# A change to a kernel

A Trainium2 kernel in raw Bass. Each change is traced through the code before it is run; then its result is given, and at the end why.

## The inputs

From the reference program:

~~~python
D_MODEL = 1024
BATCH = 1
SEQ = 256
DEPTH = 1
HEAD_DIM = 64
DA_HEADS = 4
DA_QK = DA_HEADS * 2 * HEAD_DIM
DA_V = DA_HEADS * 2 * HEAD_DIM
NA_HEADS = 8
NA_W = NA_HEADS * HEAD_DIM
GRID_W = 64
NA_ROWS = 8
NA_COLS = 16
Q_BLOCK = 128
D_FF = int(math.ceil(8 * D_MODEL / 3 / 256) * 256)
IN_COLS = 2 * DA_QK + DA_V + 3 * NA_W + 2 * D_MODEL
EPS = 1e-6
NEG = -1e30
MLA_HEADS = 8
MLA_NOPE_DIM = 64
MLA_ROPE_DIM = 32
MLA_QK_DIM = MLA_NOPE_DIM + MLA_ROPE_DIM
MLA_V_DIM = 64
MLA_WIDTH = MLA_HEADS * MLA_V_DIM
MLA_Q_RANK = 384
MLA_KV_RANK = 256
ROPE_THETA = 10000.0
GLA_HEADS = 4
GLA_DV = D_MODEL // 2
GLA_DK = GLA_DV // 2
GLA_HEAD_K = GLA_DK // GLA_HEADS
GLA_HEAD_V = GLA_DV // GLA_HEADS
GLA_GATE_RANK = 16
GLA_GATE_TAU = 16.0
GLA_CHUNK = 64
D_FF_2 = -(-8 * D_MODEL // (3 * 256)) * 256
NORM_EPS = 1e-6
IN_SIZES = (MLA_Q_RANK, MLA_KV_RANK, MLA_ROPE_DIM,
            GLA_DK, GLA_DK, GLA_DV, GLA_GATE_RANK, GLA_DV,
            D_MODEL, D_MODEL)
def setup_inputs(seed=0):
    out = dict(first_inputs(seed))
    for name, value in second_inputs(seed + 1).items():
        if name != "x":
            out[name + "_2"] = value
    return out
def setup_inputs(seed=0):
    import zlib
    import numpy as np
    out = dict(_drawn_inputs(seed))
    spreads = {}
    factors = {'subln_w': 3.056,
     'rpb': 2.714,
     'post_mix_w': 2.982,
     'pre_ffn_w': 3.124,
     'post_ffn_w': 4.538,
     'ln_mix_2': 6.456,
     'mla_norm_cq_2': 8.0,
     'mla_norm_ckv_2': 8.0,
     'gla_b_gate_2': 6.942,
     'gla_norm_2': 8.0,
     'ln_ffn_2': 16.566,
     'final_norm_2': 8.075}
    for name, (base, spread) in spreads.items():
        noise = np.random.default_rng([zlib.crc32(name.encode()), seed]).standard_normal(out[name].shape)
        drawn = base * np.exp(spread * noise) if base else spread * noise
        out[name] = __import__('jax').numpy.asarray(drawn.astype(out[name].dtype))
    for name, factor in factors.items():
        out[name] = (out[name] * factor).astype(out[name].dtype)
    return out
~~~

## The kernel

This version passes the check below. Parts that the changes do not touch are left out, as marked.

~~~python
import math
from contextlib import ExitStack
import concourse.bass as bass
from concourse import mybir
F32 = mybir.dt.float32
F32R = mybir.dt.float32r
BF16 = mybir.dt.bfloat16
I32 = mybir.dt.int32
U32 = mybir.dt.uint32
ALU = mybir.AluOpType
ACT = mybir.ActivationFunctionType
AX = mybir.AxisListType
P = 128
SEQ = 256
TOKS = SEQ // P
D = 1024
KD = D // P
# ... lines 18 to 22 left out
DA_HEADS, NA_HEADS, HD = 4, 8, 64
# ... lines 24 to 26 left out
MLA_H, NOPE, ROPE, MLA_QK, MLA_V = 8, 64, 32, 96, 64
Q_RANK, KV_RANK = 384, 256
GLA_H, GLA_DK, GLA_DV, GLA_CHUNK = 4, 64, 128, 64
LEVELS = (32, 16, 8, 4, 2, 1)
GAIN_COLS = {"pre_mix_w": (0, 8), "pre_ffn_w": (8, 8), "ln_mix_2": (16, 8), "ln_ffn_2": (24, 8),
# ... lines 32 to 37 stand in the diff
    ("v_a_q_b", ("w_in",), KD, ((0, 1024, 512, 0), (0, 1536, 512, 512))),
    ("k_b_v_b", ("w_in",), KD, ((0, 2048, 512, 0), (0, 2560, 512, 512))),
# ... lines 40 to 62 left out
SC = {s[0]: s for s in SUPER}
# ... lines 64 to 93 left out
    name, kt = UNITS[u]
# ... lines 95 to 97 left out
    name, kt = UNITS[u]
# ... lines 99 to 105 left out
def timeline(last=None):
    out = []
    def do(*step):
        return ("do",) + step
# ... lines 110 to 122 left out
    def run(name, sizes, after={}, halves=False):
        first, n = 0, SC[name][2]
        for size in sizes:
            for t in range(TOKS):
                kts = range(first, first + size)
# ... lines 128 to 145 left out
        after = {(1, 1): [do("ffn_turn", f"{up}5", 1)]}
# ... lines 147 to 167 left out
    for i in range(8):
# ... lines 169 to 175 left out
        q[e + 3] += [do("pv", "da", i), do("da_out", i)]
        if i % 4 == 3:
            q[e + 4].append(do("da_norm", i // 4))
# ... lines 179 to 189 stand in the diff
    mm("k_b_v_b", 4, q[0:8], 1, 2)
    mm("gate_a", 4, q[8:16], 1, 2)
# ... lines 192 to 200 left out
    run("gla_qk", [4, 4], {(0, 0): [do("latent_turn", 0)], (0, 2): [do("gate_lr_turn", 1)],
                           (1, 0): [do("latent_turn", 1)], (1, 2): [do("decay_logits")],
                           (1, 7): [do("decay_sums")]})
# ... lines 204 to 216 stand in the diff
    mm("gla_v_og", 4, g[0:8], 1, 2)
    run("uq", [3])
# ... lines 219 to 221 left out
    m[0] = [do("mla_turn", 0), do("gla_heads", 1)]
    m[1] = [do("mla_turn", 1)]
    m[2] = [do("turn_y", "gla", 0)]
# ... lines 225 to 234 stand in the diff
    run("mla_o", [4], {(1, 2): [do("norm_turn", "merged2", 0)]})
    run("out2", [4, 4], {(0, 2): [do("norm_turn", "merged2", 1)], (1, 5): [do("norm_turn", "ffn2", 0)]})
    ffn("up2", "down2", "ffn2", None)
    return out
def program(nc, known, last, ins, out):
    marks, counts, sems = {}, {}, {}
    steps = timeline(last)
    ctx = ExitStack()
    with ctx:
        def tick(name, key=None, by=1):
            if name not in sems:
                sems[name] = ctx.enter_context(nc.semaphore(name))
            counts[name] = counts.get(name, 0) + by
            marks[name, key] = counts[name]
            return sems[name], by
        def at(name, key=None):
            if name not in sems:
                sems[name] = ctx.enter_context(nc.semaphore(name))
            return sems[name], known.get((name, key), 1) if known else 1
        def last_of(name):
            return sems[name], counts[name]
        def sb(name, shape, dtype=F32, scope=ctx):
# ... lines 257 to 260 left out
        lo = sb("weights_low", [P, RING, 1024], F32R)
        row = sb("row", [P, TOKS, D])
        hT = [sb("h_high", [P, KD, SEQ], F32R), sb("h_low", [P, KD, SEQ], F32R)]
        yT = [sb("y_high", [P, KD, SEQ], F32R), sb("y_low", [P, KD, SEQ], F32R)]
        gain = sb("gain", [P, D])
        ident = sb("ident", [P, P])
# ... lines 267 to 269 left out
        after = sb("sum_after", [P, P])
        lmask = sb("level_mask", [P, 7, GLA_CHUNK])
# ... lines 272 to 283 left out
        def sb1(name, shape, dtype=F32):
# ... lines 285 to 300 left out
        with ExitStack() as s:
            gqk = sb("gla_qk", [P, TOKS, 512], F32, s)
            gv = sb("gla_v", [P, TOKS, 512], F32, s)
            gqT = sb("gla_q_T", [P, 2, SEQ], F32, s)
            gkT = sb("gla_k_T", [P, 2, SEQ], F32, s)
# ... lines 306 to 309 left out
            ED = sb("level_decay", [P, 2, SEQ], F32, s)
            QE = sb("level_decay_2", [P, 2, SEQ], F32, s)
            gz, EDs = QE, (ED, QE, gl)
            AC = sb("gla_attn_parts", [P, 2, 4, GLA_CHUNK], F32, s)
# ... lines 314 to 337 left out
        acc = ctx.enter_context(nc.psum_tensor("acc", [P, 4, 512], F32))
        aux = [ctx.enter_context(nc.psum_tensor(f"aux{i}", [P, 512], F32)) for i in range(4)]
# ... lines 340 to 343 left out
        def stat(key, n=1):
            if key not in cols:
                cols[key] = free_col[0]
                free_col[0] += n
                assert free_col[0] <= 256
            return stats[:, cols[key]:cols[key] + n]
# ... lines 350 to 402 left out
        def att_q(kind, hb, i):
            qt, n = divmod(i, 4)
# ... lines 405 to 408 left out
        def att_k(kind, hb, i):
            qt, n = divmod(i, 4)
# ... lines 411 to 413 left out
        def att_keys(kind, i):
            return (i // 4 + 1) * P if kind == "mla" else SEQ
        bank_of, busy_until = {}, [-1] * 4
# ... lines 417 to 420 left out
        for i, st in enumerate(steps):
            if st[0] != "do":
                continue
            kind, *a = st[1:]
# ... lines 425 to 431 stand in the diff
                for e in range(2):
                    key = (a[0], 2 * a[1] + e)
                    bank_of[key] = min(range(4), key=lambda n: busy_until[n])
# ... lines 435 to 446 left out
        probs = {"da": T1, "na": T1, "mla": T2}
        probs_T = {"da": PT1, "na": PT1, "mla": PT2}
        block = ctx.enter_context(nc.Block())
        @block.sync
        def _(sp):
# ... lines 452 to 459 left out
            def weights(u):
                name = UNITS[u][0]
                slot = u % RING
# ... lines 463 to 466 left out
                for m, kt, c, w, d in loads(u):
                    src = dram[SC[name][1][m]][0, kt * P:(kt + n) * P, c:c + w].rearrange("(j p) c -> p j c", p=P)
                    dst = tile[:, :, d:d + w]
                    if n == 1:
                        dst, src = dst[:, 0, :], src[:, 0, :]
# ... lines 472 to 488 left out
            flat = gates1.rearrange("p g t d -> p (g t d)")
            for r in range(2):
                src = bass.AP(tensor=dram["rpb"].tensor,
# ... lines 492 to 522 left out
        def _(act):
# ... lines 524 to 632 left out
            GAIN = {"ffn": ("down", "post_ffn_w"), "mix2": ("final", "final_norm_2")}
            def step(kind, *a):
# ... lines 635 to 645 left out
                elif kind == "norm_turn":
# ... lines 647 to 652 left out
                    if t == TOKS - 1 and tag in GAIN:
                        key, src = GAIN[tag]
                        src = ins[src]
                        src = src if len(src.shape) == 2 else src.rearrange("(a n) -> a n", a=1)
# ... lines 657 to 675 left out
                elif kind == "score":
                    kind, i = a
                    n = att_keys(kind, i)
                    T = probs[kind]
                    act.wait_ge(*at("logits", (kind, i)))
                    for hb in range(2):
# ... lines 682 to 685 left out
                        j.then_inc(*tick("probs", (kind, i)))
                elif kind == "turn_p":
                    kind, i = a
                    act.wait_ge(*at("turned", ("p", kind, i)))
                    if i >= 2:
                        act.wait_ge(*at("pv_done", (kind, i - 2)))
                    w = {"da": 1, "na": 2, "mla": 2}[kind]
                    n = att_keys(kind, i)
                    nc.scalar.activation(
                        probs_T[kind][:, i % 2, 0:w * 256].rearrange("p (h n) -> p h n", h=w)[:, :, 0:n],
                        aux[bank_of[kind, i]][:, 0:w * 256].rearrange("p (h n) -> p h n", h=w)[:, :, 0:n], ACT.Copy)\
                        .then_inc(*tick("turned_out", ("p", kind, i)))
                elif kind == "da_out":
                    i, = a
                    qt, n = divmod(i, 4)
                    act.wait_ge(*at("pv_done", ("da", i)))
                    nc.scalar.activation(row[:, qt, 512 + n * P:512 + n * P + P], aux[bank_of["da", i]][:, 0:P],
                                         ACT.Copy).then_inc(*tick("act", ("da_out", i)))
                    if i >= 2:
                        act.wait_ge(*at("sumsq", ("da_head", i - 2)))
                    junk = lam_in[:, 2 * (i % 2):2 * (i % 2) + 2, :].rearrange("p a b -> p (a b)")
                    nc.scalar.activation(junk, aux[bank_of["da", i]][:, 0:P], ACT.Square,
                                         accum_out=stat(("ss", ("da", qt)), 4)[:, n:n + 1])\
# ... lines 709 to 714 stand in the diff
                elif kind == "ffn_turn":
                    name, t = a
# ... lines 717 to 724 left out
                elif kind == "gla_qk_turn":
                    t, = a
                    act.wait_ge(*at("turned", ("gla_qk", t)))
# ... lines 728 to 731 left out
                    i.then_inc(*tick("turned_out", ("gla_qk", t)))
                elif kind == "gate_lr_turn":
                    t, = a
                    act.wait_ge(*at("turned", ("lr", t)))
                    nc.scalar.activation(lrT[:, t * P:(t + 1) * P], aux[2 + t][0:16, 0:P], ACT.Copy)\
                        .then_inc(*tick("turned_out", ("lr", t)))
# ... lines 738 to 743 left out
                elif kind == "decay_sums":
                    act.wait_ge(*at("gla_done", "sums"))
# ... lines 746 to 749 left out
                elif kind == "decay_q":
                    act.wait_ge(*at("act", "bT"))
                    act.wait_ge(*at("pool", "attn_zero"))
# ... lines 753 to 759 left out
                elif kind == "gla_decay":
                    n, = a
                    e = EDs[n % 3]
# ... lines 763 to 769 stand in the diff
                            nc.scalar.activation(AT[s, :, :, hb, c, :].rearrange("p t f i -> p (t f) i"),
                                                 AC[s, hb, :, :], ACT.Copy).then_inc(*tick("act", "attn_blocks"))
                elif kind == "gla_output":
                    t, = a
                    act.wait_ge(*at("gla_done", ("out", t)))
# ... lines 775 to 778 left out
                elif kind == "mla_turn":
                    t, = a
                    for b in range(4):
                        act.wait_ge(*at("turned", ("mla", t, b)))
                        dst = (qmT, kmT)[b // 2]
                        nc.scalar.activation(dst[:, 4 * (b % 2):4 * (b % 2) + 4, t * P:(t + 1) * P],
                                             aux[b][0:MLA_QK, :].rearrange("p (k s) -> p k s", k=4), ACT.Copy)\
                            .then_inc(*tick("turned_out", ("mla", t, b)))
            def load_gains(name):
                c, n = GAIN_COLS[name]
                src = ins[name].rearrange("a (n p) -> (a n) p", p=P)
                act.dma_start(grow[c:c + n, :], src).then_inc(
# ... lines 791 to 812 left out
        def _(pe):
            reader = {}
# ... lines 815 to 823 left out
            def fill_zeros(n):
                for _ in range(n):
                    nc.tensor.matmul(aux[2][:, 0:P], row[:, 0, 0:P], row[:, 0, 0:P], start=True, stop=True)
            def into(bank):
                if bank in reader:
                    pe.wait_ge(*at(*reader[bank]))
            def turn(key, bank, tiles, read):
                into(bank)
                for n, src in enumerate(tiles):
                    w = src.shape[-1]
                    i = nc.tensor.transpose(aux[bank][0:w, n * P:(n + 1) * P], src, ident[:, :])
                i.then_inc(*tick("turned", key))
                reader[bank] = read
            def slices(ap, n):
                return [ap[:, k * P:(k + 1) * P] for k in range(n)]
# ... lines 839 to 842 left out
            def product(name, t, kt, half_):
# ... lines 844 to 846 left out
                kts = SC[name][2]
                tag = OPERAND_READY.get(name)
                late_low = None
                if kt == 0:
# ... lines 851 to 857 stand in the diff
                if kt == 4 and tag in NORMED:
                    pe.wait_ge(*at("turned_low", (tag, t, 1)))
                if name in ("down", "down2") and kt % 4 == 0:
                    pe.wait_ge(*at("turned_low", (name.replace("down", "up") + str(kt // 4), t)))
# ... lines 862 to 864 left out
                sl = slice(t * P, (t + 1) * P)
                if late_low and name != "qk_a":
                    passes = ((xh, hi), (xh, lo), (xl, hi))
# ... lines 868 to 874 stand in the diff
                    if late_low and lhs is xl:
                        pe.wait_ge(*at(*late_low))
                    if half_ is not None:
# ... lines 878 to 907 left out
            def step(kind, *a):
                if kind == "norm_turn":
                    tag, t, *part = a
                    src = row if tag.startswith("merged") else x
                    for b in part or range(2):
                        if tag == "mix":
                            pe.wait_ge(*at(f"x_loaded{t}_{b}"))
                        elif tag.startswith("merged"):
# ... lines 916 to 921 stand in the diff
                    into(2)
                    fill(a[0])
# ... lines 924 to 929 left out
                elif kind == "qk_a_turn":
                    t, = a
                    pe.wait_ge(*at("acc_act", ("qk_a", t)))
                    for b, r in ((0, ("vec", ("q_a", t))), (1, ("turned_out", ("k_a", t)))):
                        turn(("qk_a", t, b), 2 * t + b, slices(row[:, t, 512 * b:512 * b + 512], 4), r)
                elif kind in ("q_b_turn", "k_b_turn"):
                    t, = a
                    pe.wait_ge(*at("acc_act", ("v_a_q_b" if kind == "q_b_turn" else "k_b_v_b", t)))
                    turn((kind[:3], t), bank_of[kind[:3], t], slices(row[:, t, 0:512], 4),
                         ("turned_out", (kind[:3], t)))
                elif kind == "pair":
                    kind, j = a
                    if j == 0:
                        if kind == "da":
                            pe.wait_ge(*at("vec", ("q_a", 1)))
                            pe.wait_ge(*at("turned_out", ("k_a", 1)))
# ... lines 946 to 959 left out
                elif kind == "score":
# ... lines 961 to 963 left out
                    if i == 0:
                        pe.wait_ge(*at("turned_out", ("mla", 1, 3)))
                    bank = bank_of[kind, i]
# ... lines 967 to 972 left out
                    reader[bank] = ("logits", (kind, i))
# ... lines 974 to 980 stand in the diff
                        for kt in range(att_keys(kind, i) // P):
                            m = nc.tensor.transpose(aux[bank][:, hb * 256 + kt * P:hb * 256 + (kt + 1) * P],
                                                    T[:, i % 2, hb * 256 + kt * P:hb * 256 + (kt + 1) * P],
                                                    ident[:, :])
                    m.then_inc(*tick("turned", ("p", kind, i)))
                    reader[bank] = ("turned_out", ("p", kind, i))
                elif kind == "pv":
                    kind, i = a
                    qt, n = divmod(i, 4)
                    pe.wait_ge(*at("turned_out", ("p", kind, i)))
                    if i == 0:
                        v, s = {"da": (va, ("acc_vec", ("v_a_q_b", 1))), "na": (vb, ("acc_vec", ("k_b_v_b", 1))),
                                "mla": (vm, ("acc_vec", ("ukv", 1)))}[kind]
                        pe.wait_ge(*at(*s))
# ... lines 995 to 1010 stand in the diff
                           "na": row[:, t, 512:1024]}[kind]
                    pe.wait_ge(*at("vec", ("y", kind, t)))
                    turn(("y", kind, t), bank_of["y", kind, t], slices(src, 4), ("turned_low", ("y", kind, t)))
# ... lines 1014 to 1024 left out
                elif kind == "gla_qk_turn":
                    t, = a
                    pe.wait_ge(*at("acc_act", ("gla_qk", t)))
# ... lines 1028 to 1032 left out
                elif kind == "decay_logits":
                    into(0)
                    pe.wait_ge(*at("small2_loaded"))
                    pe.wait_ge(*at("turned_out", ("lr", 1)))
# ... lines 1037 to 1039 left out
                    m.then_inc(*tick("gla_done", "logits"))
                    reader[0] = ("vec", "z")
                elif kind == "decay_sums":
# ... lines 1043 to 1052 left out
                        m = nc.tensor.matmul(aux[1][:, t * 256:t * 256 + 256], after[:, :], gl[:, t, :],
                                             start=True, stop=True)
# ... lines 1055 to 1081 stand in the diff
                    into(3)
                    pe.wait_ge(*at("acc_vec", ("gla_v_og", 1)))
                    for c, b, col in ((0, 2, 0), (2, 2, 256), (1, 3, 0)):
# ... lines 1085 to 1090 left out
                    m.then_inc(*tick("gla_done", "state"))
                    reader[2] = reader[3] = ("vec", "states")
                elif kind == "gla_output":
# ... lines 1094 to 1096 left out
                    pe.wait_ge(*at("act", "attn_blocks"))
                    bank = bank_of["out", t]
# ... lines 1099 to 1113 left out
                    m.then_inc(*tick("gla_done", ("out", t)))
                    reader[bank] = ("act", ("gla_sq", t))
                elif kind == "mla_turn":
# ... lines 1117 to 1119 left out
                    pe.wait_ge(*at("acc_act", ("ukv", t)))
                    for b in range(4):
                        src = (row[:, t, 0:768].rearrange("p (h d) -> p h d", h=MLA_H), ktm[:, t, :, :])[b // 2]
# ... lines 1123 to 1129 stand in the diff
            reader[3] = ("gains", 0)
            for st in steps:
                if st == ("do", "norm_turn", "mix", 1, 0):
# ... lines 1133 to 1136 left out
        def _(dve):
# ... lines 1138 to 1160 left out
            def then(i):
                i.then_inc(*tick("vec_chain"))
                dve.wait_ge(*last_of("vec_chain"))
            def signal(i, name, key, wait=False):
                i.then_inc(*tick(name, key))
                if wait:
                    dve.wait_ge(*last_of(name))
            def turned_low(key, bank, n, dst, kt0, t, scale=1.0):
# ... lines 1169 to 1177 left out
            def bcast(ap, n):
                return ap.rearrange("p (k o) -> p k o", o=1).to_broadcast([P, ap.shape[1], n])
            def residual(name, t, c, b):
                src = aux[0][:, 0:256] if b == 2 else acc[:, 2 * t + b, :]
# ... lines 1182 to 1208 left out
                    signal(nc.vector.tensor_scalar(va[:, t, :], a0, scaled("mix", t), None, ALU.mult),
                           "acc_vec", (name, t))
                elif name == "k_b_v_b":
                    signal(nc.vector.tensor_scalar(vb[:, t, :], a1, scaled("mix", t), None, ALU.mult),
                           "acc_vec", (name, t))
# ... lines 1214 to 1219 left out
                    i = nc.vector.scalar_tensor_tensor(two(g), acc_of(t), scaled("mix", t), two(bias),
                                                       ALU.mult, ALU.add)
# ... lines 1222 to 1302 left out
                    signal(nc.vector.tensor_copy(ktm[:, t, :, NOPE:MLA_QK], k), "vec", ("k_rotated", t))
# ... lines 1304 to 1308 left out
            def step(kind, *a):
# ... lines 1310 to 1318 left out
                elif kind == "bias":
# ... lines 1320 to 1323 left out
                    flat = gates1.rearrange("p g t d -> p (g t d)")
# ... lines 1325 to 1328 left out
                    signal(nc.vector.tensor_tensor(nbias[:, :, n, :], far, w, ALU.subtract), "vec", ("bias", n))
                elif kind == "distance":
# ... lines 1331 to 1334 left out
                    signal(nc.vector.tensor_scalar(lam[:, 2:3], lam[:, 2:3], -(0.8 - 0.6), None, ALU.add), "vec",
                           "lambda", True)
                elif kind == "norm_turn":
# ... lines 1338 to 1347 stand in the diff
                                .then_inc(*tick("turned_low", (tag, t, b)))
                            continue
                        turned_low((tag, t, b), 2 * t + b, 4, hT, 4 * b, t,
                                   0.5 if tag.startswith("merged") else 1.0)
                elif kind == "gain_turn":
                    dve.wait_ge(*at("gains_turned", 1))
# ... lines 1354 to 1356 left out
                elif kind == "qk_a_turn":
                    t, = a
                    dve.wait_ge(*at("turned", ("qk_a", t, 0)))
# ... lines 1360 to 1362 left out
                elif kind == "score":
                    kind, i = a
                    qt, n = divmod(i, 4)
                    T = probs[kind]
                    keys = att_keys(kind, i)
# ... lines 1368 to 1372 left out
                    if i >= 2:
                        dve.wait_ge(*at("turned", ("p", kind, i - 2)))
                    elif kind == "na":
                        dve.wait_ge(*at("turned", ("p", "da", 6 + i)))
                    for hb in range(2):
                        if kind == "da":
                            add, scale = dist[:, qt, :], 4.0 ** -(n + 1)
                        elif kind == "na":
                            add, scale = nbias[:, 2 * n + hb, 2 - 2 * qt:6 - 2 * qt, :].rearrange(
                                "p t j -> p (t j)"), 1.0
                        else:
                            add, scale = causal[:, SEQ - keys:SEQ], MLA_QK ** -0.5
# ... lines 1385 to 1389 left out
                elif kind == "combine":
                    i, = a
                    T = T1[:, i % 2, :]
                    dve.wait_ge(*at("probs", ("da", i)))
# ... lines 1394 to 1402 left out
                elif kind == "da_heads":
                    qt, = a
                    dve.wait_ge(*at("rstd", ("da", qt)))
                    o = ob1[:, qt, :].rearrange("p (h d) -> p h d", h=4)
# ... lines 1407 to 1424 stand in the diff
                elif kind == "ffn_turn":
                    name, t = a
# ... lines 1427 to 1442 left out
                elif kind == "decay_logits":
                    dve.wait_ge(*at("gla_done", "logits"))
# ... lines 1445 to 1452 left out
                elif kind == "gla_decay":
                    n, = a
                    m = LEVELS[n]
# ... lines 1456 to 1462 stand in the diff
                    nc.vector.tensor_tensor(e[:, :, 0:m], ref, b[:, :, 0:m], ALU.subtract)\
                        .then_inc(*tick("vec", ("level_diff", n)))
                    nc.vector.tensor_tensor(e[:, :, m:2 * m], b[:, :, m:2 * m], ref, ALU.subtract)\
                        .then_inc(*tick("vec", ("level_diff", n)))
# ... lines 1467 to 1472 stand in the diff
                        nc.vector.tensor_tensor(e[:, :, half_], e[:, :, half_], T[:, :, half_], ALU.mult)\
                            .then_inc(*tick("vec", ("level_k", n)))
                elif kind == "decay_k":
                    dve.wait_ge(*at("act", "kdec_exp"))
                    dve.wait_ge(*at("acc_act", ("gla_qk", 1)))
                    signal(nc.vector.tensor_tensor(kdec[:, :, :], kdec[:, :, :], gqk[:, :, 256:512], ALU.mult),
                           "vec", "kdec")
                elif kind == "decay_q":
                    dve.wait_ge(*at("act", "dchunk"))
                    for hb in range(2):
# ... lines 1483 to 1506 stand in the diff
                    then(nc.vector.tensor_copy(ST[:, 0, :, :].rearrange("p f e -> p (f e)"), aux[2][:, 0:256]))
                    for c, b, col in ((1, 3, 0), (2, 2, 256)):
# ... lines 1509 to 1566 left out
        def _(pool):
            g = nc.gpsimd
            def then(i):
                i.then_inc(*tick("pool_chain"))
                pool.wait_ge(*last_of("pool_chain"))
            def done(i, name, key):
                i.then_inc(*tick(name, key))
                pool.wait_ge(*last_of(name))
# ... lines 1575 to 1683 left out
            for t in range(TOKS):
                rstd("sumsq", ("mix", t), D)
            for i, st in enumerate(steps):
                if st == ("do", "latent_turn", 0):
# ... lines 1688 to 1695 stand in the diff
                    take_half(*st[1:])
                elif st[0] in ("mm", "ahead"):
                    continue
# ... lines 1699 to 1728 left out
~~~

## The check

Each version is built for the chip and then run in the instruction-level simulator with its race detector on. The run must end, and the outputs must be finite and agree with the reference within bounds. A version can fail by a data race, a semaphore race, a deadlock, NaN or inf, wrong values, a read of memory that it has not written, or a refusal by the build. The simulator fills memory that was never written with NaN and refuses most reads of bytes that still belong to an earlier tile.

## Change 1, to the kernel above

~~~diff
--- before.py
+++ after.py
@@ -32,6 +32,7 @@
              "mla_norm_cq_2": (32, 3), "mla_norm_ckv_2": (35, 2), "subln_w": (37, 1), "gla_norm_2": (38, 1)}
 N_GAIN = 39
 RING = 9
+TILED = ("na", "mla")
 PIECES = (slice(0, 512), slice(512, 768), slice(768, 1024))
 SUPER = [
     ("qk_a", ("w_in",), KD, ((0, 0, 512, 0), (0, 512, 512, 512))),
@@ -179,11 +180,10 @@
             q[e + 5].append(do("da_heads", i // 4))
             q[20 + i // 4].append(do("turn_y", "da", i // 4))
         q[10 + e].append(do("score", "na", i))
+        q[11 + e].append(do("share", "na", i))
         q[12 + e].append(do("turn_p", "na", i))
         q[13 + e] += [do("pv", "na", i), do("heads_out", "na", i)]
-        if i % 4 == 3:
-            q[22 + i // 4].append(do("turn_y", "na", i // 4))
-    FIRST_OF = ("q_b_turn", "k_b_turn", "pv", "da_out", "heads_out", "turn_p", "combine", "pair", "score",
+    FIRST_OF = ("q_b_turn", "k_b_turn", "pv", "da_out", "heads_out", "turn_p", "combine", "share", "pair", "score",
                 "da_norm", "da_heads", "turn_y")
     order = lambda slot: sorted(slot, key=lambda st: FIRST_OF.index(st[1]) if st[1] in FIRST_OF else -1)
     q = [order(slot) for slot in q]
@@ -204,13 +204,17 @@
     g = [[] for _ in range(16)]
     g[0] = [do("gla_qk_turn", 0), do("gla_decay", 0)]
     g[1] = [do("gla_qk_turn", 1), do("gla_decay", 1)]
-    for n, slot in enumerate((2, 3, 4, 6, 8, 10)):
-        g[slot] = [do("gla_level", n), do("gla_keys", n)] + ([do("gla_decay", n + 2)] if n + 2 < len(LEVELS) else [])
+    g[2] = [do("gla_diag"), do("gla_keys", 0), do("gla_decay", 2)]
+    g[3] = [do("gla_keys", 1)]
+    g[4] = [do("gla_levels", 0), do("gla_keys", 2), do("gla_decay", 3)]
     g[5] = [do("rope_k")]
+    g[6] = [do("gla_keys", 3), do("gla_decay", 4)]
     g[7] = [do("decay_k")]
+    g[8] = [do("gla_levels", 1), do("gla_keys", 4), do("gla_decay", 5)]
     g[9] = [do("decay_q")]
+    g[10] = [do("gla_keys", 5)]
     g[11] = [do("gla_state")]
-    g[12] = [do("gla_level", len(LEVELS)), do("attn_blocks")]
+    g[12] = [do("gla_levels", 2), do("attn_blocks")]
     g[13] = [do("gla_output", 0)]
     g[14] = [do("gla_output", 1)]
     g[15] = [do("gla_heads", 0)]
@@ -225,10 +229,9 @@
     m[3] = [do("turn_y", "gla", 1)]
     for i in range(8):
         m[i + 2].append(do("score", "mla", i))
+        m[i + 3].append(do("share", "mla", i))
         m[i + 4].append(do("turn_p", "mla", i))
         m[i + 5] += [do("pv", "mla", i), do("heads_out", "mla", i)]
-        if i % 4 == 3:
-            m[i + 7].append(do("turn_y", "mla", i // 4))
     m = [order(slot) for slot in m]
     mm("gate_b2", 4, m[0:8], 1, 2)
     mm("gla_o", 4, m[8:16], 0, 1)
@@ -425,7 +428,7 @@
             if kind in ("norm_turn", "qk_a_turn", "latent_turn"):
                 for b in (2 * a[1 if kind == "norm_turn" else 0], 2 * a[1 if kind == "norm_turn" else 0] + 1):
                     busy_until[b] = max(busy_until[b], i)
-            elif kind in ("mla_turn", "gla_level", "gla_state", "decay_sums", "gla_qk_turn"):
+            elif kind in ("mla_turn", "gla_levels", "gla_state", "decay_sums", "gla_qk_turn"):
                 for b in range(4):
                     busy_until[b] = max(busy_until[b], i)
             elif kind == "pair":
@@ -709,6 +712,13 @@
                         .then_inc(*tick("sumsq", ("da_head", i)))
                     if n == 3:
                         marks["sumsq", ("da", qt)] = counts["sumsq"]
+                elif kind == "heads_out" and a[0] in TILED:
+                    kind, i = a
+                    qt, n = divmod(i, 4)
+                    act.wait_ge(*at("pv_done", (kind, i)))
+                    nc.scalar.activation(yT[0][:, {"na": 4, "mla": 0}[kind] + n, qt * P:(qt + 1) * P],
+                                         aux[bank_of[kind, i]][:, 0:P], ACT.Copy)\
+                        .then_inc(*tick("turned_high", ("heads", kind, i)))
                 elif kind == "turn_y":
                     kind, t = a
                     turned_high(("y", kind, t), bank_of["y", kind, t], 4, yT, {"da": 0, "na": 4, "mla": 0, "gla": 4}[kind], t)
@@ -763,7 +773,7 @@
                     act.wait_ge(*at("vec", ("level_diff", n)))
                     nc.scalar.activation(e[:, :, :], e[:, :, :], ACT.Exp).then_inc(*tick("act", ("level_exp", n)))
                 elif kind == "attn_blocks":
-                    act.wait_ge(*at("vec", ("level", len(LEVELS))))
+                    act.wait_ge(*at("vec", ("level", len(LEVELS) - 1)))
                     for c in range(2):
                         s = slice(c * 64, c * 64 + 64)
                         for hb in range(2):
@@ -851,7 +861,10 @@
                     for s in acc_reader.get(t, ()):
                         pe.wait_ge(*at(*s))
                     if tag in NORMED:
-                        pe.wait_ge(*at("turned_high_vec" if (name, t) == ("qk_a", 0) else "turned_high", (tag, t, 0)))
+                        if (name, t) == ("qk_a", 0):
+                            pe.wait_ge(*at("turned_high_vec", "mix_first"))
+                        else:
+                            pe.wait_ge(*at("turned_high", (tag, t, 0)))
                         late_low = ("turned_low", (tag, t, 0))
                     elif tag:
                         pe.wait_ge(*at("turned_low", operand_key(tag, t)))
@@ -868,7 +881,7 @@
                 else:
                     passes = ((xh, hi), (xl, hi), (xh, lo))
                 for n, (lhs, w) in enumerate(passes):
-                    if u == 0 and t == 0 and w is lo:
+                    if u == 0 and t == 0 and lhs is xl:
                         step("norm_turn", "mix", 1, 0)
                     if t == 0 and w is lo:
                         pe.wait_ge(*at("low_ready", (u, kt) if u else "left"))
@@ -916,6 +929,13 @@
                             pe.wait_ge(*at("merged", (tag, t, b)))
                         else:
                             pe.wait_ge(*at("residual", (TURN_READY[tag][1], t, b)))
+                        if (tag, t, b) == ("mix", 0, 0):
+                            turn("mix_first", 0, slices(src[:, 0, 0:256], 2), ("turned_low", (tag, t, b)))
+                            for n in (2, 3):
+                                i = nc.tensor.transpose(aux[0][:, n * P:(n + 1) * P], src[:, 0, n * P:(n + 1) * P],
+                                                        ident[:, :])
+                            i.then_inc(*tick("turned", (tag, t, b)))
+                            continue
                         turn((tag, t, b), 2 * t + b, slices(src[:, t, 512 * b:512 * b + 512], 4),
                              ("turned_low", (tag, t, b)))
                 elif kind == "warm":
@@ -974,7 +994,8 @@
                 elif kind == "turn_p":
                     kind, i = a
                     T = probs[kind]
-                    pe.wait_ge(*at(*((("vec", ("combined", i)) if kind == "da" else ("probs", (kind, i))))))
+                    pe.wait_ge(*(at("vec", ("combined", i)) if kind == "da" else at("vec", ("share", kind, i)) if kind in TILED else
+                                  at("probs", (kind, i))))
                     bank = bank_of[kind, i]
                     into(bank)
                     for hb in range(1 if kind == "da" else 2):
@@ -995,16 +1016,27 @@
                     v = {"da": va, "na": vb, "mla": vm}[kind]
                     bank = bank_of[kind, i]
                     kts = att_keys(kind, i) // P
-                    for hb in range(1 if kind == "da" else 2):
-                        c = slice(n * P, n * P + P) if kind == "da" else \
-                            slice((2 * n + hb) * HD, (2 * n + hb) * HD + HD)
-                        d = slice(0, P) if kind == "da" else slice(hb * HD, hb * HD + HD)
-                        for kt in range(kts):
-                            m = nc.tensor.matmul(aux[bank][:, d],
+                    if kind not in TILED:
+                        for hb in range(1 if kind == "da" else 2):
+                            c = slice(n * P, n * P + P) if kind == "da" else \
+                                slice((2 * n + hb) * HD, (2 * n + hb) * HD + HD)
+                            d = slice(0, P) if kind == "da" else slice(hb * HD, hb * HD + HD)
+                            for kt in range(kts):
+                                m = nc.tensor.matmul(aux[bank][:, d],
+                                                     probs_T[kind][:, i % 2, hb * 256 + kt * P:hb * 256 + (kt + 1) * P],
+                                                     v[:, kt, c], start=(kt == 0), stop=(kt == kts - 1))
+                        m.then_inc(*tick("pv_done", (kind, i)))
+                        reader[bank] = ("sumsq", ("da_head", i)) if kind == "da" else ("vec", ("heads", kind, i))
+                        return
+                    for kt in range(kts):
+                        for hb in range(2):
+                            c = (2 * n + hb) * HD
+                            m = nc.tensor.matmul(aux[bank][hb * HD:hb * HD + HD, 0:P], v[:, kt, c:c + HD],
                                                  probs_T[kind][:, i % 2, hb * 256 + kt * P:hb * 256 + (kt + 1) * P],
-                                                 v[:, kt, c], start=(kt == 0), stop=(kt == kts - 1))
-                    m.then_inc(*tick("pv_done", (kind, i)))
-                    reader[bank] = ("sumsq", ("da_head", i)) if kind == "da" else ("vec", ("heads", kind, i))
+                                                 start=(kt == 0), stop=(kt == kts - 1))
+                            if kt == kts - 1:
+                                m.then_inc(*tick("pv_done", (kind, i)))
+                    reader[bank] = ("turned_low", ("heads", kind, i))
                 elif kind == "turn_y":
                     kind, t = a
                     src = {"gla": ob2[:, t, :], "mla": ob2[:, t, :], "da": ob1[:, t, :],
@@ -1055,27 +1087,26 @@
                     m.then_inc(*tick("gla_done", "sums"))
                     reader[0] = ("act", "bT")
                     reader[1] = ("act", "kdec_exp")
-                elif kind == "gla_level":
-                    n, = a
-                    if n == 0:
-                        pe.wait_ge(*at("turned_out", ("gla_qk", 1)))
-                        q, k = gqT, gkT
-                    else:
-                        pe.wait_ge(*at("vec", ("level_k", n - 1)))
-                        q = k = EDs[(n - 1) % 3]
-                    for hb in range(2):
-                        b = 2 * (n % 2) + hb
+                elif kind == "gla_levels":
+                    j, = a
+                    banks_ = (2 * (j % 2), 2 * (j % 2) + 1)
+                    for b in banks_:
                         into(b)
-                        r = slice(hb * 64, hb * 64 + 64)
-                        for t in range(TOKS):
-                            for f in range(2):
-                                for c in range(2):
-                                    s = slice(t * P + c * 64, t * P + c * 64 + 64)
-                                    m = nc.tensor.matmul(
-                                        aux[b][c * 64:c * 64 + 64, (2 * t + f) * 64:(2 * t + f) * 64 + 64],
-                                        k[r, f, s], q[r, f, s], start=True, stop=True)
-                        reader[b] = ("vec", ("level", n))
-                    m.then_inc(*tick("gla_done", ("level", n)))
+                    for n in (2 * j, 2 * j + 1):
+                        pe.wait_ge(*at("vec", ("level_k", n)))
+                        e = EDs[n % 3]
+                        for hb, b in enumerate(banks_):
+                            r = slice(hb * 64, hb * 64 + 64)
+                            for t in range(TOKS):
+                                for f in range(2):
+                                    col = 256 * (n % 2) + (2 * t + f) * 64
+                                    for c in range(2):
+                                        s = slice(t * P + c * 64, t * P + c * 64 + 64)
+                                        m = nc.tensor.matmul(aux[b][c * 64:c * 64 + 64, col:col + 64],
+                                                             e[r, f, s], e[r, f, s], start=True, stop=True)
+                    m.then_inc(*tick("gla_done", ("levels", j)))
+                    for b in banks_:
+                        reader[b] = ("vec", ("level", 2 * j + 1))
                 elif kind == "gla_state":
                     pe.wait_ge(*at("vec", "kdec"))
                     into(2)
@@ -1123,7 +1154,7 @@
                         turn(("mla", t, b), b, [src[:, 4 * (b % 2) + n, :] for n in range(4)],
                              ("turned_out", ("mla", t, b)))
             pe.wait_ge(*at("vec", "zeros"))
-            fill_zeros(8)
+            fill_zeros(7)
             pe.wait_ge(*at("pool", "ident"))
             pe.wait_ge(*at("first_gain"))
             nc.tensor.transpose(aux[3][:, 0:KD], grow[0:KD, :], ident[0:KD, 0:KD]).then_inc(*tick("gains_turned", 0))
@@ -1338,10 +1369,11 @@
                     tag, t, *part = a
                     for b in part or range(2):
                         if (tag, t, b) == ("mix", 0, 0):
-                            dve.wait_ge(*at("turned", (tag, t, b)))
-                            signal(nc.vector.tensor_copy(hT[0][:, 0:4, 0:P],
-                                                         aux[0][:, :].rearrange("p (k s) -> p k s", k=4)),
-                                   "turned_high_vec", (tag, t, b))
+                            for n, key in ((0, "mix_first"), (2, (tag, t, b))):
+                                dve.wait_ge(*at("turned", key))
+                                signal(nc.vector.tensor_copy(hT[0][:, n:n + 2, 0:P], aux[0][:, n * P:n * P + 2 * P]
+                                                             .rearrange("p (k s) -> p k s", k=2)),
+                                       "turned_high_vec", key)
                             dve.wait_ge(*at("turned_high_vec", (tag, t, b)))
                             nc.vector.tensor_tensor(hT[1][:, 0:4, 0:P], aux[0][:, :].rearrange("p (k s) -> p k s", k=4),
                                                     hT[0][:, 0:4, 0:P].bitcast(F32), ALU.subtract)\
@@ -1407,18 +1439,27 @@
                     signal(nc.vector.tensor_tensor(o, row[:, qt, 512:1024].rearrange("p (h d) -> p h d", h=4),
                                                    bcast(stat(("rstd", ("da", qt)), 4), P), ALU.mult),
                            "vec", ("y", "da", qt))
-                elif kind == "heads_out":
+                elif kind == "share":
                     kind, i = a
                     qt, n = divmod(i, 4)
-                    dve.wait_ge(*at("pv_done", (kind, i)))
+                    keys = att_keys(kind, i)
+                    T = probs[kind][:, i % 2, :]
+                    dve.wait_ge(*at("probs", (kind, i)))
                     r = stat(("sum", kind, qt), 8)[:, 2 * n:2 * n + 2]
                     then(nc.vector.reciprocal(r, r))
-                    o = row[:, qt, 512:1024] if kind == "na" else ob2[:, qt, :]
-                    o = o[:, n * P:n * P + P].rearrange("p (h d) -> p h d", h=2)
-                    signal(nc.vector.tensor_tensor(o, aux[bank_of[kind, i]][:, 0:P].rearrange("p (h d) -> p h d", h=2),
-                                                   bcast(r, HD), ALU.mult), "vec", ("heads", kind, i))
+                    for hb in range(2):
+                        p = T[:, hb * 256:hb * 256 + keys]
+                        nc.vector.tensor_scalar(p, p, r[:, hb:hb + 1], None, ALU.mult)\
+                            .then_inc(*tick("vec", ("share", kind, i)))
+                elif kind == "heads_out" and a[0] in TILED:
+                    kind, i = a
+                    qt, n = divmod(i, 4)
+                    dve.wait_ge(*at("turned_high", ("heads", kind, i)))
+                    k, s = {"na": 4, "mla": 0}[kind] + n, slice(qt * P, (qt + 1) * P)
+                    nc.vector.tensor_tensor(yT[1][:, k, s], aux[bank_of[kind, i]][:, 0:P], yT[0][:, k, s].bitcast(F32),
+                                            ALU.subtract).then_inc(*tick("turned_low", ("heads", kind, i)))
                     if n == 3:
-                        marks["vec", ("y", kind, qt)] = counts["vec"]
+                        marks["turned_low", ("y", kind, qt)] = counts["turned_low"]
                 elif kind == "turn_y":
                     kind, t = a
                     turned_low(("y", kind, t), bank_of["y", kind, t], 4, yT, {"da": 0, "na": 4, "mla": 0, "gla": 4}[kind], t)
@@ -1456,7 +1497,7 @@
                     if n == 0:
                         dve.wait_ge(*at("act", "bT"))
                     if n >= 3:
-                        dve.wait_ge(*at("gla_done", ("level", n - 2)))
+                        dve.wait_ge(*at("gla_done", ("levels", (n - 3) // 2)))
                     b = bT.rearrange("p f (b s) -> p (f b) s", s=2 * m)
                     e = EDs[n % 3].rearrange("p f (b s) -> p (f b) s", s=2 * m)
                     ref = b[:, :, m - 1:m].to_broadcast([P, 512 // (2 * m), m])
@@ -1467,6 +1508,8 @@
                 elif kind == "gla_keys":
                     n, = a
                     m = LEVELS[n]
+                    if n == 0:
+                        dve.wait_ge(*at("turned_out", ("gla_qk", TOKS - 1)))
                     dve.wait_ge(*at("act", ("level_exp", n)))
                     e, k, q = (T.rearrange("p f (b s) -> p (f b) s", s=2 * m) for T in (EDs[n % 3], gkT, gqT))
                     for half_, T in ((slice(0, m), k), (slice(m, 2 * m), q)):
@@ -1483,24 +1526,37 @@
                         s = slice(hb * 64, hb * 64 + 64)
                         signal(nc.vector.tensor_tensor(qdec[s, hb, :, :], qdec[s, hb, :, :], gqT[s, :, :], ALU.mult),
                                "vec", "qdec")
-                elif kind == "gla_level":
-                    n, = a
-                    dve.wait_ge(*at("gla_done", ("level", n)))
-                    if n == 0:
-                        dve.wait_ge(*at("pool", "attn_zero"))
-                        dve.wait_ge(*at("pool", "level_masks"))
-                    else:
-                        dve.wait_ge(*at("vec", ("level", n - 1)))
-                    w = 2 * LEVELS[n - 1] if n else 1
-                    upper = slice(w // 2, w)
-                    mask = lmask[:, n, :].bitcast(U32).rearrange("p (o b s) -> p o b s", o=1, s=w)[:, :, :, upper]
-                    shape = [P, 4, GLA_CHUNK // w, w - w // 2]
+                elif kind == "gla_diag":
+                    dve.wait_ge(*at("acc_act", ("gla_qk", TOKS - 1)))
+                    flat = rt.rearrange("p a h b d -> p (a h b d)")
+                    then(nc.vector.scalar_tensor_tensor(
+                        flat.rearrange("p (t f) -> p t f", t=TOKS), gqk[:, :, 0:256], GLA_DK ** -0.5,
+                        gqk[:, :, 256:512], ALU.mult, ALU.mult))
+                    dot = stat("gla_diag", 8)
+                    then(nc.vector.tensor_reduce(dot, flat.rearrange("p (k d) -> p k d", d=GLA_DK), AX.X, ALU.add))
+                    dve.wait_ge(*at("pool", "level_masks"))
+                    mask = lmask[:, 0, :].rearrange("p (o s) -> p o s", o=1).to_broadcast([P, 4, GLA_CHUNK])
                     for hb in range(2):
-                        i = nc.vector.copy_predicated(
-                            AC[:, hb, :, :].rearrange("p k (b s) -> p k b s", s=w)[:, :, :, upper],
-                            mask.to_broadcast(shape),
-                            aux[2 * (n % 2) + hb][:, 0:256].rearrange("p (k b s) -> p k b s", k=4, s=w)[:, :, :, upper])
-                        i.then_inc(*tick("vec", ("level", n)))
+                        nc.vector.tensor_tensor(AC[:, hb, :, :], mask,
+                                                bcast(dot.rearrange("p (k b) -> p b k", b=2)[:, hb, :], GLA_CHUNK),
+                                                ALU.mult).then_inc(*tick("vec", "diag"))
+                elif kind == "gla_levels":
+                    j, = a
+                    dve.wait_ge(*at("gla_done", ("levels", j)))
+                    for n in (2 * j, 2 * j + 1):
+                        dve.wait_ge(*at("vec", ("level", n - 1) if n else "diag"))
+                        w = 2 * LEVELS[n]
+                        upper = slice(w // 2, w)
+                        mask = lmask[:, n + 1, :].bitcast(U32).rearrange("p (o b s) -> p o b s", o=1, s=w)[:, :, :, upper]
+                        shape = [P, 4, GLA_CHUNK // w, w - w // 2]
+                        c = 256 * (n % 2)
+                        for hb in range(2):
+                            i = nc.vector.copy_predicated(
+                                AC[:, hb, :, :].rearrange("p k (b s) -> p k b s", s=w)[:, :, :, upper],
+                                mask.to_broadcast(shape),
+                                aux[2 * (j % 2) + hb][:, c:c + 256]
+                                .rearrange("p (k b s) -> p k b s", k=4, s=w)[:, :, :, upper])
+                            i.then_inc(*tick("vec", ("level", n)))
                 elif kind == "gla_state":
                     dve.wait_ge(*at("gla_done", "state"))
                     dve.wait_ge(*at("act", "dchunk"))
@@ -1688,8 +1744,7 @@
                     pool.wait_ge(*at("mm_done", ("down", 1)))
                     for n in range(2):
                         then(g.memset(qdec[64 - 64 * n:128 - 64 * n, n, :, :], 0.0))
-                    then(g.memset(AT[:, :, :, :, :, :].rearrange("p a b c d e -> p (a b c d e)"), 0.0))
-                    done(g.memset(AC[:, :, :, :].rearrange("p a b c -> p (a b c)"), 0.0), "pool", "attn_zero")
+                    done(g.memset(AT[:, :, :, :, :, :].rearrange("p a b c d e -> p (a b c d e)"), 0.0), "pool", "attn_zero")
                 if st[0] == "take":
                     take(*st[1:])
                 elif st[0] == "take_half":
~~~

### Trace

1. The hunks, in order.
- `TILED = ("na", "mla")`: new constant.
- First timeline: adds `share` for na at slot 11+e, removes `turn_y` for na, puts `share` into `FIRST_OF`.
- GLA timeline: `gla_level` becomes `gla_diag` (slot 2) and `gla_levels` 0, 1, 2 (slots 4, 8, 12). `gla_decay` 3, 4, 5 sit at slots 4, 6, 8.
- MLA timeline: adds `share` at i+3, removes `turn_y`.
- Bank planner: renames to `gla_levels`.
- ACT `heads_out`: copies `aux[bank][:, 0:P]` into `yT[0]`, ticks `turned_high`.
- ACT `attn_blocks`: waits for `("level", 5)`.
- PE `product`: waits for `"mix_first"`; the `norm_turn mix 1 0` insertion moves to `lhs is xl`.
- PE `norm_turn`: `aux[0]` is filled by two transposes with a tick, then two more.
- PE `turn_p`: waits for `share`.
- PE `pv`: transposed product into partitions 0:64 and 64:128.
- PE `gla_levels`: two levels per bank pair, columns 0:256 and 256:512.
- `fill_zeros(7)`.
- DVE `norm_turn`: two copies out of `aux[0]`.
- DVE `share` and `heads_out`: scales `T`, writes `yT[1]`.
- DVE `gla_decay` and `gla_keys`: changed waits.
- DVE `gla_diag` and `gla_levels`: write `rt`, `stat("gla_diag", 8)`, `AC`.
- POOL: the memset of `AC` goes.

2. The split of `aux[0]`, PE side. `turn("mix_first", 0, slices(src[:, 0, 0:256], 2), ...)` writes columns 0:128 and 128:256 on all 128 partitions. It ticks `turned` to a value v, marked `"mix_first"`. The loop `for n in (2, 3)` follows with no wait. It writes `aux[0][:, 256:384]` and `aux[0][:, 384:512]`, then ticks v+1. `aux[0]` is `[P, 512]` fp32, 2048 bytes per partition, which is one bank.

3. The same split, DVE side. Trip n=0 waits for `at("turned", "mix_first")`, value v, and reads `aux[0][:, 0:256]`. Trip n=2 waits for v+1 and reads 256:512. Does anything separate the read of trip n=0 from transposes 2 and 3? The read needs only v. The transposes wait on no DVE semaphore. `into(bank)` runs once, inside `turn`, before transpose 0. So TensorE writes and VectorE reads bank `aux[0]`, in all four quadrants, with no order between them. The Trainium skill, "PSUM — Partial Sum Buffer", states that two engines on the same bank and quadrant collide even at disjoint columns, and that PSUM is to be guarded by bank and quadrant, not by address. The earlier code read the bank only after all four transposes. The missing order is structural, holds on every schedule, and comes at the first turn of the kernel. This is a PSUM bank conflict.

4. The `hT[0]` readers in `product`. At kt=0 of `("qk_a", 0)` PE waits only for `"mix_first"`, which covers `hT[0][:, 0:2]`. For `qk_a` the passes are `(xh, hi), (xl, hi), (xh, lo)`. The `xl` pass waits for `late_low = ("turned_low", ("mix", 0, 0))`. That subtract follows `dve.wait_ge(*at("turned_high_vec", (tag, t, b)))`, the second copy. So kt=2 and kt=3, if issued after that pass, read complete data. How kt and halves are ordered lies in lines left out.

5. The moved insertion. At u=0, t=0 it now fires at pass 1 instead of pass 2, once per call as before. `norm_turn mix 1 0` uses bank 2·1+0 = 2, not `aux[0]`, and waits for `x_loaded1_0`, a DMA. It adds no wait on DVE work that depends on later PE work.

6. `share`. It waits for `probs (kind, i)`, and `then` orders the reciprocal before the two `tensor_scalar`. Each ticks `vec`; the mark holds the last count, so `turn_p` waits for both. For mla i=0, keys=128 and the columns are 0:128 and 256:384; for i=7, keys=256 and they are 0:256 and 256:512. The next write of that `T` half, score i+2, waits for `turned ("p", kind, i)`, which follows `share`. Whether `probs` also covers the sum column is set in lines left out.

7. Transposed `pv`. `lhsT = v[:, kt, c:c+64]` is [128, 64], the moving operand is [128, 128], the output is [64, 128] at partition 0 or 64. For n=3, hb=1, c=448 and the slice ends at 512. The two groups interleave: kt=0 hb=0 start, kt=0 hb=1 start, kt=1 hb=0, kt=1 hb=1. hb=0 covers quadrants 0 and 1, hb=1 quadrants 2 and 3. A start clears bits only on the quadrants written, so neither group wipes the other. `pv_done` ticks twice per i and the mark is the second. The bank was last read by the ACT copy of `turn_p`, and `pv` waits for `turned_out`.

8. `heads_out`. ACT reads the bank after `pv_done`, and DVE reads it after `turned_high`, so the two reads are serial. `reader[bank]` is the DVE tick. The mark `("turned_low", ("y", kind, qt))` is set at n=3 for the projection. One open question: mla now writes `yT[:, 0:4]` from `m[5]`, earlier than `turn_y` did. The earlier matmuls that read those columns come before `pv_done` on PE, whose matmuls complete in order. Whether the planner's `busy_until` still covers this longer use is left out; `into` guards the reuse in any case.

9. Reuse of `EDs`. `gla_levels` j reads `EDs[2j % 3]` and `EDs[(2j+1) % 3]`. Decay 3 rewrites `EDs[0]` and waits for levels 0. Decay 4 rewrites `EDs[1]` and waits for (4−3)//2 = 0. Decay 5 rewrites `EDs[2]` and waits for levels 1. Each wait names the last reader. On DVE, keys 0 and 1 precede levels 0 at slot 4, keys 2 and 3 precede levels 1 at slot 8, keys 4 and 5 precede slot 12. No cycle forms.

10. Banks of `gla_levels`: j=0 uses 0 and 1, j=1 uses 2 and 3, j=2 uses 0 and 1 after `into` waits for level 1. The largest column is 256+192+64 = 512. The row tiles hb=0 and hb=1 write different banks. DVE reads only after `gla_done ("levels", j)`, the last matmul. `gla_state` does `into(2)` and `into(3)` against level 3.

11. `gla_diag`. `gqk` columns split as head = 2f+hb, so `flat` has k = 4t+2f+hb. The view `p (k b) -> p b k` at hb gives index 2t+f, the same as the matmul columns. The multiply writes all of `AC[:, hb]`, which replaces the memset before any `copy_predicated`, and level 0 waits for `"diag"`. `attn_zero` still ticks on `AT`; ACT waits for it in `decay_q`, ahead of `attn_blocks`. Whether `gqT` carries the factor `GLA_DK ** -0.5`, the size of `rt`, its other users such as `rope_k`, and the total of `stat` columns are all in lines left out.

12. Weighing. The attention and GLA changes close wherever their lines are printed. The read of `aux[0][:, 0:256]` by DVE against transposes 2 and 3 has no wait between them and comes before any other changed code. The forecast is a data race in the form of a PSUM bank conflict on `aux[0]`.

Verdict before the run: it fails with a data race (chance of passing: 22 in 100).

### Result

The version failed with a data race.

~~~text
PsumBankConflict: PSUM bank conflict (core 0): DVE READ(aux0) and the earlier PE WRITE(aux0) both use PSUM bank 4, partitions 0-31, and nothing orders them: the earlier instruction is PE instruction #12 and engine DVE is only synchronized with PE instructions through #10.
Prior Instruction I-1980 :  PE Matmult out=[dt.float32@aux0_set+384:[[512, 128], [1, 128]]] in=[dt.float32@ident_set:[[128, 128], [1, 128]], dt.float32@x_set+384:[[2048, 128], [1, 128]]] start_tensor_calc=True stop_tensor_calc=True is_transpose=True tile_size=(128, 128) tile_position=(0, 0)  update:S[turned]++1
Current Instruction I-6517 : DVE TensorCopy wait:S[turned]>=1 out=[dt.float32r@h_high_set:[[2048, 128], [256, 2], [1, 128]]] in=[dt.float32@aux0_set:[[512, 128], [1, 256]]]  update:S[turned_high_vec]++1
~~~

## Trying a fix

Step 3 found it: DVE's copy of `aux0` columns 0:256 waits for `turned` at 1. PE instruction #12, writing at +384, is outside the order through #10. The first copy must wait for `(tag, t, b)`; the split copies stay.

~~~diff
--- before.py
+++ after.py
@@ -1370,6 +1370,6 @@
                     for b in part or range(2):
                         if (tag, t, b) == ("mix", 0, 0):
+                            dve.wait_ge(*at("turned", (tag, t, b)))
                             for n, key in ((0, "mix_first"), (2, (tag, t, b))):
-                                dve.wait_ge(*at("turned", key))
                                 signal(nc.vector.tensor_copy(hT[0][:, n:n + 2, 0:P], aux[0][:, n * P:n * P + 2 * P]
                                                              .rearrange("p (k s) -> p k s", k=2)),
~~~

The wait now covers all four transposes, so no PE write to `aux0` is open when DVE reads. The product still starts after the copy of two blocks, and no PE step needed for the transposes waits on DVE, so no cycle arises. No space or count is added. A fault hidden behind this one is the risk: the uses of `rt`, the stat total and waits on removed keys rest on left-out lines. Chance of passing: 73 in 100.

The patched version passed the check.

The run confirms that the wait for `(tag, t, b)` closes the fault; it was not run on a chip. It gives up the overlap of the first copy with transposes 2 and 3, and nothing waits for the PE tick `"mix_first"` now. "must wait" is too strong: another bank for one half would do. "no PE step needed for the transposes waits on DVE" is false: `pe.wait_ge(*at("vec", "zeros"))` precedes them, without a cycle.

## Why change 1 failed

The deciding rule comes from the Trainium skill, "PSUM — Partial Sum Buffer": PSUM is to be guarded by bank and quadrant, since disjoint columns do not keep two engines apart. Before the change these lines were protected because the one copy waited for a tick on the fourth transpose. By the same page a chip that overlaps the two accesses raises `PSUM_COLLISION` and can return wrong data.

The trace in hindsight. Step 3 decided it, with step 2 showing that `aux[0]` is one bank. One phrase in step 12 is false: the read does not come before any other changed code, since the changed `fill_zeros(7)` runs on PE ahead of the first turn; the verdict does not rest on it. Steps 4, 6, 8 and 11 left points to lines not printed: the kt order, the sum column behind `probs`, the bank planner, and `rt`, the `gqT` scale and the `stat` total. The patched version keeps the code of steps 6, 8 and 11 and the product's wait of step 4, and its pass settles those doubts for the simulator only.

To carry over. When a group of PE writes into one PSUM tensor is split so that a reader can start early, check whether the remaining writes land in the same 2 KiB bank and quadrant. A tick after the first part orders nothing against the later part, even at disjoint columns.
